# Prologue rework: residual load shared between ScalarE and VectorE, squares taken from PSUM, PE warm-up, reordered first norm

A Trainium2 kernel in raw Bass, reviewed for correctness before it was run.

## The reference

~~~python
import math
import jax, jax.numpy as jnp
from jax import lax
import numpy as np
D_MODEL = 1024
BATCH = 1
SEQ = 256
DEPTH = 2
DEC_BATCH = 8
DEC_SEQ = 8
PAST_LEN = 2048
PAGE_SIZE = 128
CHUNK = 128
D_A = D_MODEL // 2
CH_A = 128
G_A = D_A // CH_A
D_B = D_MODEL // 2
EXPAND_B = 128
H_B = D_B // EXPAND_B
DK_B = EXPAND_B
DV_B = D_B // H_B
HGRN_CHUNK = 64
SPLITS = [D_A, D_A, D_B, D_B, D_B, D_B, D_MODEL, D_MODEL]
IN_COLS = sum(SPLITS)
D_FF = ((8 * D_MODEL // 3 + 127) // 128) * 128
N_EXPERTS = 8
TOP_K = 2
N_DENSE = (DEPTH + 1) // 2
N_MOE = DEPTH // 2
EPS = 1e-6
kernel_name = "gmlp_hgrn2_gated_hybrid_step"
def rms_norm(x, g):
    xf = x.astype(jnp.float32)
    y = xf * lax.rsqrt(jnp.mean(xf * xf, axis=-1, keepdims=True) + EPS)
    return (y * g.astype(jnp.float32)).astype(x.dtype)
def layer_norm(x, g, b):
    xf = x.astype(jnp.float32)
    mu = jnp.mean(xf, axis=-1, keepdims=True)
    xc = xf - mu
    y = xc * lax.rsqrt(jnp.mean(xc * xc, axis=-1, keepdims=True) + EPS)
    return (y * g.astype(jnp.float32) + b.astype(jnp.float32)).astype(x.dtype)
def chunk_spatial_gate(u, v, w_s, b_s):
    bsz, L, _ = v.shape
    n = -(-L // CHUNK)
    pad = n * CHUNK - L
    vp = jnp.pad(v, ((0, 0), (0, pad), (0, 0))).reshape(bsz, n, CHUNK, G_A, CH_A)
    w = w_s * jnp.tril(jnp.ones((CHUNK, CHUNK), w_s.dtype))
    mixed = jnp.einsum('gts,bnsgc->bntgc', w, vp) + b_s.T[None, None, :, :, None]
    mixed = mixed.reshape(bsz, n * CHUNK, D_A)[:, :L]
    return u * mixed
def hgrn2_recurrence(q, logf, k, v, s0):
    bsz, L, H, _ = q.shape
    DV = v.shape[-1]
    C = math.gcd(L, HGRN_CHUNK)
    n = L // C
    def to_chunks(t):
        return t.reshape(bsz, n, C, H, t.shape[-1]).swapaxes(0, 1)
    causal = jnp.tril(jnp.ones((C, C), bool))[None, :, :, None, None]
    def step(S, inp):
        qc, gc, kc, vc = inp
        G = jnp.cumsum(gc, axis=1)
        o_inter = jnp.einsum('bthd,bhdv->bthv', qc * jnp.exp(G), S)
        decay = jnp.exp(jnp.where(causal, G[:, :, None] - G[:, None, :], -jnp.inf))
        scores = jnp.einsum('bthd,bshd,btshd->bhts', qc, kc, decay)
        o_intra = jnp.einsum('bhts,bshv->bthv', scores, vc)
        G_last = G[:, -1]
        k_dec = kc * jnp.exp(G_last[:, None] - G)
        S = jnp.exp(G_last)[..., None] * S + jnp.einsum('bshd,bshv->bhdv', k_dec, vc)
        return S, o_inter + o_intra
    S, o = lax.scan(step, s0, (to_chunks(q), to_chunks(logf), to_chunks(k), to_chunks(v)))
    return o.swapaxes(0, 1).reshape(bsz, L, H, DV), S
def token_mixer(xn, s0, lb, w_in, ln_v_g, ln_v_b, w_spatial, b_spatial, hgrn_norm_g,
                w_branch_a, w_branch_b, w_out):
    bsz, L, _ = xn.shape
    z = xn @ w_in
    cuts = list(np.cumsum(SPLITS)[:-1])
    u, v, q, fz, iz, gz, gate_a, gate_b = jnp.split(z, cuts, axis=-1)
    u = jax.nn.gelu(u, approximate=False)
    v = layer_norm(jax.nn.gelu(v, approximate=False), ln_v_g, ln_v_b)
    a = chunk_spatial_gate(u, v, w_spatial, b_spatial)
    logf = jnp.logaddexp(jnp.log(lb), jnp.log1p(-lb) + jax.nn.log_sigmoid(fz.astype(jnp.float32)))
    kf = -jnp.expm1(logf)
    qf = jax.nn.silu(q.astype(jnp.float32))
    shp = (bsz, L, H_B, DK_B)
    o, s_new = hgrn2_recurrence(qf.reshape(shp), logf.reshape(shp), kf.reshape(shp),
                                iz.astype(jnp.float32).reshape(bsz, L, H_B, DV_B), s0)
    o = o * lax.rsqrt(jnp.mean(o * o, axis=-1, keepdims=True) + EPS)
    o = o * hgrn_norm_g.astype(jnp.float32).reshape(H_B, DV_B)
    b = o.reshape(bsz, L, D_B).astype(xn.dtype) * jax.nn.silu(gz)
    merged = jax.nn.sigmoid(gate_a) * (a @ w_branch_a) + jax.nn.sigmoid(gate_b) * (b @ w_branch_b)
    return merged @ w_out, s_new, v
def swiglu(h, w_gate, w_up, w_down):
    return (jax.nn.silu(h @ w_gate) * (h @ w_up)) @ w_down
def moe_swiglu(h, router_w, w_gate, w_up, w_down):
    logits = (h @ router_w).astype(jnp.float32)
    top_v, top_i = lax.top_k(logits, TOP_K)
    gates = jax.nn.softmax(top_v, axis=-1)
    combine = jnp.sum(jax.nn.one_hot(top_i, N_EXPERTS, dtype=jnp.float32) * gates[..., None], axis=-2)
    combine = combine.astype(h.dtype)
    out = jnp.zeros_like(h)
    for e in range(N_EXPERTS):
        out = out + combine[..., e:e + 1] * swiglu(h, w_gate[e], w_up[e], w_down[e])
    return out
def trunk(x, s_in, collect_rows, params):
    (norm_mix_g, w_in, ln_v_g, ln_v_b, w_spatial, b_spatial, lower_bounds, hgrn_norm_g,
     w_branch_a, w_branch_b, w_out, norm_ffn_g, dense_w_gate, dense_w_up, dense_w_down,
     router_w, moe_w_gate, moe_w_up, moe_w_down, final_norm_g) = params
    lb_cum = jnp.cumsum(jax.nn.softmax(lower_bounds.astype(jnp.float32), axis=0), axis=0)
    lb_all = lb_cum - lb_cum[0:1]
    h = x
    states, rows = [], []
    for l in range(DEPTH):
        mix, s_new, v = token_mixer(rms_norm(h, norm_mix_g[l]), s_in[l], lb_all[l], w_in[l],
                                    ln_v_g[l], ln_v_b[l], w_spatial[l], b_spatial[l],
                                    hgrn_norm_g[l], w_branch_a[l], w_branch_b[l], w_out[l])
        h = h + mix
        hn = rms_norm(h, norm_ffn_g[l])
        if l % 2 == 0:
            i = l // 2
            h = h + swiglu(hn, dense_w_gate[i], dense_w_up[i], dense_w_down[i])
        else:
            i = l // 2
            h = h + moe_swiglu(hn, router_w[i], moe_w_gate[i], moe_w_up[i], moe_w_down[i])
        states.append(s_new)
        if collect_rows:
            rows.append(v)
    y = rms_norm(h, final_norm_g)
    new_rows = jnp.stack(rows) if collect_rows else None
    return y, jnp.stack(states), new_rows
def setup_inputs(seed: int = 0) -> dict:
    key = jax.random.key(seed)
    ks = jax.random.split(key, 24)
    f32 = jnp.float32
    def nrm(k, shape, scale):
        return jax.random.normal(k, shape, f32) * scale
    def gain(k, shape):
        return 1.0 + 0.05 * jax.random.normal(k, shape, f32)
    return {
        "x_prompt": nrm(ks[0], (BATCH, SEQ, D_MODEL), 1.0),
        "x_sample": nrm(ks[1], (DEC_BATCH, DEC_SEQ, D_MODEL), 1.0),
        "state_hgrn": nrm(ks[2], (DEPTH, DEC_BATCH, H_B, DK_B, DV_B), 0.5),
        "norm_mix_g": gain(ks[3], (DEPTH, D_MODEL)),
        "w_in": nrm(ks[4], (DEPTH, D_MODEL, IN_COLS), D_MODEL ** -0.5),
        "ln_v_g": gain(ks[5], (DEPTH, D_A)),
        "ln_v_b": nrm(ks[6], (DEPTH, D_A), 0.02),
        "w_spatial": nrm(ks[7], (DEPTH, G_A, CHUNK, CHUNK), CHUNK ** -0.5),
        "b_spatial": gain(ks[8], (DEPTH, G_A, CHUNK)),
        "lower_bounds": nrm(ks[9], (DEPTH, D_B), 0.5),
        "hgrn_norm_g": gain(ks[10], (DEPTH, D_B)),
        "w_branch_a": nrm(ks[11], (DEPTH, D_A, D_MODEL), D_A ** -0.5),
        "w_branch_b": nrm(ks[12], (DEPTH, D_B, D_MODEL), D_B ** -0.5),
        "w_out": nrm(ks[13], (DEPTH, D_MODEL, D_MODEL), D_MODEL ** -0.5),
        "norm_ffn_g": gain(ks[14], (DEPTH, D_MODEL)),
        "dense_w_gate": nrm(ks[15], (N_DENSE, D_MODEL, D_FF), D_MODEL ** -0.5),
        "dense_w_up": nrm(ks[16], (N_DENSE, D_MODEL, D_FF), D_MODEL ** -0.5),
        "dense_w_down": nrm(ks[17], (N_DENSE, D_FF, D_MODEL), D_FF ** -0.5),
        "router_w": nrm(ks[18], (N_MOE, D_MODEL, N_EXPERTS), D_MODEL ** -0.5),
        "moe_w_gate": nrm(ks[19], (N_MOE, N_EXPERTS, D_MODEL, D_FF), D_MODEL ** -0.5),
        "moe_w_up": nrm(ks[20], (N_MOE, N_EXPERTS, D_MODEL, D_FF), D_MODEL ** -0.5),
        "moe_w_down": nrm(ks[21], (N_MOE, N_EXPERTS, D_FF, D_MODEL), D_FF ** -0.5),
        "final_norm_g": gain(ks[22], (D_MODEL,)),
    }
def reference(x_prompt, x_sample, state_hgrn, norm_mix_g, w_in, ln_v_g, ln_v_b, w_spatial,
              b_spatial, lower_bounds, hgrn_norm_g, w_branch_a, w_branch_b, w_out, norm_ffn_g,
              dense_w_gate, dense_w_up, dense_w_down, router_w, moe_w_gate, moe_w_up,
              moe_w_down, final_norm_g):
    params = (norm_mix_g, w_in, ln_v_g, ln_v_b, w_spatial, b_spatial, lower_bounds, hgrn_norm_g,
              w_branch_a, w_branch_b, w_out, norm_ffn_g, dense_w_gate, dense_w_up, dense_w_down,
              router_w, moe_w_gate, moe_w_up, moe_w_down, final_norm_g)
    s_zero = jnp.zeros((DEPTH, x_prompt.shape[0], H_B, DK_B, DV_B), jnp.float32)
    y_prompt, s_prompt, _ = trunk(x_prompt, s_zero, False, params)
    y_sample, s_sample, v_rows = trunk(x_sample, state_hgrn.astype(jnp.float32), True, params)
    new_state_hgrn_prompt = s_prompt.astype(x_prompt.dtype)
    new_state_hgrn_sample = s_sample.astype(state_hgrn.dtype)
    new_state_chunk_v_sample = v_rows
    return (y_prompt, y_sample, new_state_hgrn_prompt, new_state_hgrn_sample, new_state_chunk_v_sample)
_drawn_inputs = setup_inputs
def setup_inputs(seed=0):
    import zlib
    import numpy as np
    out = dict(_drawn_inputs(seed))
    spreads = {}
    factors = {}
    for name, (base, spread) in spreads.items():
        noise = np.random.default_rng([zlib.crc32(name.encode()), seed]).standard_normal(out[name].shape)
        drawn = base * np.exp(spread * noise) if base else spread * noise
        out[name] = __import__('jax').numpy.asarray(drawn.astype(out[name].dtype))
    for name, factor in factors.items():
        out[name] = (out[name] * factor).astype(out[name].dtype)
    return out
~~~

## The kernel before

This version passed the check below.

Parts that the change does not touch are left out, as marked.

~~~python
import concourse.bass as bass
from concourse import mybir
from contextlib import ExitStack
def hybrid_trunk_program(nc, A, OUT):
    F = mybir.dt.float32
    R = mybir.dt.float32r
    I32 = mybir.dt.int32
    U32 = mybir.dt.uint32
    ALU = mybir.AluOpType
    ACT = mybir.ActivationFunctionType
    D = A["x_prompt"].shape[2]
    TP = A["x_prompt"].shape[1]
    NSEQ, LS = A["x_sample"].shape[0], A["x_sample"].shape[1]
    T = TP + NSEQ * LS
    LAYERS = A["w_in"].shape[0]
    KD = D // 128
    DA = A["ln_v_g"].shape[1]
    H = DA // 128
    FF = A["dense_w_gate"].shape[2]
    KF = FF // 128
    NE = A["router_w"].shape[2]
    TOK = [(0, 128), (128, 128), (256, 64)]
    NT = len(TOK)
    STAT = [(t0, 0) if sz == 128 else (t0 + sz - 128, 128 - sz) for t0, sz in TOK]
    CH = 64
    NPC = TP // CH
    PAIRS = TP // 128
    EPS = 1e-6
    LEVELS = [32, 16, 8, 4, 2, 1]
    COL = {"u": 0, "v": DA, "q": 2 * DA, "forget": 3 * DA, "value": 4 * DA, "out_gate": 5 * DA,
           "gate_a": 6 * DA, "gate_b": 6 * DA + D}
    CHUNK = 2048
    AHEAD = 3
    PIECE = CHUNK // 2
    RING = 2 * AHEAD
    BANKS = 4
# ... lines 37 to 63 left out
    MIX = [("forget", 0), ("forget", 1), ("q", 0), ("q", 1), ("value", 0), ("value", 1), ("v", 0), ("v", 1),
# ... lines 65 to 67 left out
    KCUT = [(0, 8), (8, 8), (16, KF - 16)]
    FFN = [(s, i) for i in range(KF // 2) for s in ("gate", "up")] + \
# ... lines 70 to 95 left out
    NDENSE = len(chunks)
    assert NDENSE % AHEAD == 0
    groups = [(512 * j, min(512, FF - 512 * j)) for j in range(-(-FF // 512))]
    ECH = []
# ... lines 100 to 106 left out
    NEC = len(ECH)
    assert NEC % AHEAD == 0
    NG = len(groups)
    closing = {(s, j): max(i for i, x in enumerate(ECH) if x[0] == s and x[1] == j)
               for s in ("gate", "up") for j in range(NG)}
    CAP = 128
    at = [-(-nc.sbuf_base // 32) * 32]
    def place(name, shape, dt=F, offset=None):
        size = 4
        for s in shape[1:]:
# ... lines 117 to 142 left out
    NROW = 2 * LAYERS * KD + 2 * LAYERS * H
# ... lines 144 to 165 left out
    BLOCKS = -(-T // CAP)
    NMORE = (BLOCKS - 1) * NE
# ... lines 168 to 180 left out
    V = later("value", [128, NT, DA], F, o); o += 4 * NT * DA
# ... lines 182 to 187 left out
    Z = later("level_product", [128, H, T], F, o); o += W5
    e_at = o
    E = later("level_decay", [128, H, T], F, o); o += W5
    Q = later("query", [128, H, T], F, o); o += W5
    k_at = o
    K = later("key", [128, H, T], F, o); o += W5
    g_at = o
    G = later("log_decay", [128, H, T], F, o); o += W5
    kdt = later("key_decayed_tok", [128, NT, DA], F, o)
    o += 4 * NT * DA
    QE = later("query_decayed", [128, H, T], F, o); o += W5
# ... lines 199 to 226 left out
    Y = later("expert_out", [128, D], F, m_at + 4 * D)
# ... lines 228 to 245 left out
    HN = nc.dram_tensor("normed_rows_kept", (T + CAP, D), F, kind="Internal").ap()
    SUM = nc.dram_tensor("sum_rows_kept", (T + CAP, D), F, kind="Internal").ap()
    ctx = ExitStack()
    bank = [ctx.enter_context(nc.psum_tensor(f"bank{i}", [128, 512], F)) for i in range(8)]
    def sem(name):
        return ctx.enter_context(nc.semaphore(name))
    raw_full = [sem(f"raw_full_{i}") for i in range(RING)]
    high_done = sem("high_done")
    low_done = sem("low_done")
    pe_mark = sem("pe_mark")
    act_emptied = sem("act_emptied")
    dve_emptied = sem("dve_emptied")
    act_link = sem("act_link")
    dve_link = sem("dve_link")
    pool_link = sem("pool_link")
    first_ready = sem("eps_ones_identity_ready")
    consts_ready = sem("other_constants_ready")
    x_in = [sem("x_prompt_in"), sem("x_sample_in")]
    rows_in = sem("param_rows_in")
    layer_in = sem("layer_params_in")
    router_in = sem("router_in")
    gfin_in = sem("final_gain_in")
    prm_psum = sem("param_columns_psum")
    prm_ready = sem("param_columns_ready")
    lb_exp = sem("lower_bound_exp")
    lb_ready = sem("lower_bound_ready")
    xt_psum = sem("x_transposed_psum")
    h_ready = sem("residual_ready")
    squared = sem("squared")
    summed = sem("square_summed")
    stat_psum = sem("mean_square_psum")
    root_ready = sem("root_ready")
    rinv_ready = sem("inverse_rms_ready")
    spread_psum = sem("inverse_rms_spread")
    xn_ready = sem("normed_ready")
    xh_ready = sem("moving_high_ready")
    xl_ready = sem("moving_low_ready")
    wst_psum = sem("spatial_transposed_psum")
    wst_ready = sem("spatial_transposed_ready")
    wsd_psum = sem("spatial_sample_psum")
    wsd_ready = sem("spatial_sample_ready")
    softplus_a = sem("softplus_forget_ready")
    logsig_ready = sem("key_argument_ready")
    bound_arg = sem("bound_argument_ready")
    softplus_b = sem("softplus_bound_ready")
    key_ready = sem("key_ready")
    cum_ready = sem("log_decay_ready")
    expg_ready = sem("decay_ready")
    qdec_ready = sem("query_decayed_ready")
# ... lines 295 to 372 left out
    MB = mark_after[-1]
    OUTS = [(t, hf_) for t in range(NT) for hf_ in range(2)]
    DOWN_BANK = 6
    KEEP_AT, CHOOSE_AT, INDEX_AT = 1, 1, 2
    LAST_TURN, ROWS_TURN = 1, 3
    NKEEP = 3
    ROW_BANK = [0, 1, 2, 3, 5, 6]
    NO = len(OUTS)
# ... lines 381 to 384 left out
        return range(c0 // 128, (c0 + cols) // 128)
    def any_extra(eng):
        eng.wait_ge(table_ready, 1)
        return eng.value_load(full[0:1, NMORE:NMORE + 1], min_val=0, max_val=1) > 0
    def extra_block(eng, n):
        more = eng.value_load(full[0:1, bass.ds(n, 1)], min_val=0, max_val=1)
        item = eng.value_load(items[0:1, bass.ds(n, 1)], min_val=0, max_val=NMORE) + NE
        return more > 0, item
    def extra_blocks(eng, run):
        with eng.If(any_extra(eng)):
            with eng.Fori(0, NMORE) as n:
                more, item = extra_block(eng, n)
                with eng.If(more):
                    run(item, n)
    def piece_width(c):
        return (chunks[c][1] * chunks[c][2] if c < NDENSE else width(c - NDENSE)) // 2
    def emptied_sem(by):
        return act_emptied if by == "act" else dve_emptied
    def base(L):
        return first_chunk[(L, "forget")]
    NLEV = len(LEVELS)
    GATES_AT, KEYS_AT, SUMS_AT, DECAYS_AT, DIAGONAL_AT, TURN_AT, SCORES_AT, LN_AT, MIX_AT = 2, 3, 4, 5, 6, 7, 7, 8, 10
    STATES_AT, OUT_AT, SAMPLE_AT, ONORM_AT, B_AT = 14, 15, 16, 20, 21
    SCORES = PAIRS + 1
    NSCORE = sum(SCORES if lv <= LS // 2 else PAIRS for lv in [0] + LEVELS)
    def score_count(L, li):
        return NSCORE * L + sum(SCORES if lv <= LS // 2 else PAIRS for lv in ([0] + LEVELS)[:li])
    def halves(X, lv, n):
        v = X[:, :, 0:n].rearrange("p h (b c) -> p h b c", c=2 * lv)
        return v[:, :, :, 0:lv], v[:, :, :, lv:2 * lv], v[:, :, :, lv - 1:lv].broadcast_to([128, H, n // (2 * lv), lv])
    def tokens_of(lv):
        return T if lv <= LS // 2 else TP
    P_MIX, P_FFN, P_LB, P_HG = 0, LAYERS * KD, 2 * LAYERS * KD, 2 * LAYERS * KD + LAYERS * H
    block = ctx.enter_context(nc.Block())
    @block.sync
    def _(sp):
        sp.dma_start(xt[:, 0:PAIRS, :], A["x_prompt"][0].rearrange("(t p) d -> p t d", p=128)).then_inc(x_in[0], 16)
        sp.dma_start(xt[0:64, PAIRS, :], A["x_sample"].rearrange("b j d -> (b j) d")).then_inc(x_in[1], 16)
        for n, (name, k) in enumerate((("norm_mix_g", KD), ("norm_ffn_g", KD), ("lower_bounds", H), ("hgrn_norm_g", H))):
            r = (P_MIX, P_FFN, P_LB, P_HG)[n]
            sp.dma_start(prow[r:r + LAYERS * k, :], A[name].rearrange("l (k p) -> (l k) p", p=128)).then_inc(rows_in, 16)
        for c, (src, kt, cols) in enumerate(chunks):
            for half in range(2):
# ... lines 428 to 441 left out
        with sp.Fori(0, NE) as e:
            load_expert(e, e)
        extra_blocks(sp, lambda item, n: load_expert(item, n % NE))
        for t in range(NT):
            sp.wait_ge(fout_ready, t + 1)
# ... lines 447 to 452 left out
    def _(pool):
# ... lines 454 to 464 left out
        nc.gpsimd.memset(ones[:], 1.0).then_inc(first_ready, 1)
        link(nc.gpsimd.memset(ident[:], 0.0))
        nc.gpsimd.affine_select(out=ident[:], in_=ident[:], compare_op=ALU.not_equal, fill=1.0, base=0,
                                pattern=[[-1, 128]], channel_multiplier=1).then_inc(first_ready, 1)
        pool.wait_ge(first_ready, 3)
        link(nc.gpsimd.affine_select(out=upper[:], in_=ones[:], compare_op=ALU.is_ge, fill=0.0, base=0,
                                     pattern=[[1, 128]], channel_multiplier=-1))
        link(nc.gpsimd.iota(iota[:], pattern=[[1, 128]], base=0, channel_multiplier=0,
                            allow_small_or_imprecise_dtypes=True))
        link(nc.gpsimd.iota(own_row[:], pattern=[[0, 1]], base=T, channel_multiplier=1,
                            allow_small_or_imprecise_dtypes=True))
        link(nc.gpsimd.iota(tok_back[:], pattern=[[128, NT]], base=-T, channel_multiplier=1,
                            allow_small_or_imprecise_dtypes=True))
        link(nc.gpsimd.memset(lmask[:], 0))
        link(nc.gpsimd.affine_select(out=lmask[:, 0, :], in_=lmask[:, 0, :], compare_op=ALU.not_equal, fill=1.0, base=0,
# ... lines 480 to 496 left out
        nc.gpsimd.tensor_copy(r8[:].rearrange("p (b t) -> p b t", t=LS),
                              ident[0:LS, 0:LS].unsqueeze(1).broadcast_to([LS, NSEQ, LS])).then_inc(consts_ready, 1)
        def load_s0(L, hd):
            pool.dma_start(s0[hd][:], A["state_hgrn"][L, :, hd].rearrange("b p v -> p b v")).then_inc(s0_in[hd], 16)
# ... lines 501 to 548 left out
        def gather():
            pool.indirect_dma_start(out=xrow[:], out_offset=None, in_=HN,
                                    in_offset=bass.IndirectOffsetOnAxis(ap=idx[:, 0:1], axis=0)).then_inc(xrow_in, 16)
        def scatter_add():
            pool.indirect_dma_start(out=SUM, out_offset=bass.IndirectOffsetOnAxis(ap=idx_s[:, 0:1], axis=0), in_=Y[:],
                                    in_offset=None, compute_op=ALU.add).then_inc(y_added, 16)
        def extra(item, n):
            chosen = pool.snap(pool.to_reg(item + 1))
# ... lines 557 to 574 left out
        pool.wait_ge(y_added, 16 * (NKEEP + NE))
        extra_blocks(pool, extra)
        for t, (t0, sz) in enumerate(TOK):
            pool.dma_start(acc[0:sz, t, :], SUM[t0:t0 + sz]).then_inc(acc_in[t], 16)
    @block.scalar
    def _(act):
        links = [0]
        fn = nc.scalar.activation
        def link(ins):
            links[0] += 1
            ins.then_inc(act_link, 1)
            act.wait_ge(act_link, links[0])
        def split_high(c, half):
            n = piece_width(c)
            p = 2 * c + half
            act.wait_ge(raw_full[p % RING], 16 * (p // RING + 1))
            if p >= RING:
                act.wait_ge(pe_mark, mark_after[p - RING])
            fn(whi[:, p % RING, 0:n], raw[:, p % RING, 0:n], ACT.Copy).then_inc(high_done, 1)
        def square(n, j):
            if n == 0:
                act.wait_ge(h_ready, j + 1)
            else:
                L, sec = (n - 1) // 2, ("w_out", "down")[(n - 1) % 2]
                act.wait_ge(dve_emptied, tile[(L, sec, j)][3])
            if 8 * n + j >= 2:
                act.wait_ge(summed, KD * n + j - 1)
            fn(sq[:, j % 2, :], h[:, j, :], ACT.Square).then_inc(squared, 1)
        def norm(n, parts=True):
            act.wait_ge(stat_psum, n + 1)
            if n:
                act.wait_ge(xn_ready, KD * n)
            fn(rcol[:], bank[4][:, 0:NT], ACT.Sqrt, bias=eps_t[:], scale=1.0 / D).then_inc(root_ready, 1)
            if parts:
                for j in range(KD):
                    act.wait_ge(xn_ready, KD * n + j + 1)
                    fn(xh[:, j, :], xn[:, j, :], ACT.Copy).then_inc(xh_ready, 1)
        def empties(L, sec, j, out, f, psz=128, cols=T, scale=1.0):
            b, mark = tile[(L, sec, j)][0:2]
            act.wait_ge(pe_mark, mark)
            fn(out, bank[b][0:psz, 0:cols], f, scale=scale).then_inc(act_emptied, 1)
        nc.scalar.preload_act_table(ACT.Sqrt)
        act.wait_ge(first_ready, 3)
        for j in range(KD):
            square(0, j)
        split_high(0, 0)
        split_high(0, 1)
        norm(0)
        for c in range(1, AHEAD):
            split_high(c, 0)
            split_high(c, 1)
        act.wait_ge(lb_ready, 1)
        link(fn(lbt[:, 3], lbt[:, 0], ACT.Abs))
        link(fn(lbt[:, 3], lbt[:, 3], ACT.Exp, scale=-1.0))
        fn(lbt[:, 4], lbt[:, 3], ACT.Ln, bias=1.0).then_inc(lb_exp, 1)
        for L in range(LAYERS):
            if L:
                norm(2 * L)
            for i, (sec, part) in enumerate(MIX):
                c = base(L) + i
                split_high(c + AHEAD, 0)
                if SAMPLE_AT < i <= SAMPLE_AT + H:
                    hd = i - SAMPLE_AT - 1
                    act.wait_ge(s0_ready, H * L + hd + 1)
                    if hd >= 2:
                        act.wait_ge(ostat_psum, H * L + hd - 1)
                    fn(sq[:, hd % 2, :], Q[:, hd], ACT.Square).then_inc(osq_ready, 1)
                if i == B_AT:
                    for hd in range(H):
                        act.wait_ge(b_ready, H * L + hd + 1)
                        fn(bhi[:, hd], Q[:, hd], ACT.Copy).then_inc(b_high, 1)
                if sec == "forget":
                    for j in (2 * part, 2 * part + 1):
                        empties(L, sec, j, G[:, j, :], ACT.Copy)
                elif sec == "q":
                    for j in (2 * part, 2 * part + 1):
                        empties(L, sec, j, Q[:, j, :], ACT.Silu)
                elif sec == "value" and part == 1:
                    for j, (_, sz) in enumerate(TOK):
                        empties(L, sec, j, V[0:sz, j, :], ACT.Copy, sz, DA)
                elif sec == "v" and part == 1:
                    if L:
# ... lines 657 to 684 left out
                if sec == "w_out":
                    for j in (2 * part, 2 * part + 1):
                        square(2 * L + 1, j)
                split_high(c + AHEAD, 1)
                if i == GATES_AT:
                    act.wait_ge(act_emptied, tile[(L, "forget", H - 1)][3])
# ... lines 691 to 711 left out
                if i == TURN_AT:
                    for j, (_, sz) in enumerate(TOK):
                        act.wait_ge(kdt_psum, NT * L + j + 1)
                        fn(kdt[0:sz, j, :], bank[4 + j][0:sz, :], ACT.Copy).then_inc(kdt_ready, 1)
                if SCORES_AT <= i + 1 < SCORES_AT + NLEV:
                    li = i + 1 - SCORES_AT
# ... lines 718 to 720 left out
                if MIX_AT <= i < MIX_AT + H:
                    g = i - MIX_AT
                    act.wait_ge(a_ready, H * L + g + 1)
                    fn(ahi[:, g], u[:, g], ACT.Copy).then_inc(a_high, 1)
                if i == OUT_AT:
                    for hd in range(H):
                        act.wait_ge(o_psum, H * L + hd + 1)
                        fn(Q[:, hd, :], bank[4 + hd][:, 0:T], ACT.Copy).then_inc(o_ready, 1)
                if i == ONORM_AT:
                    act.wait_ge(ostat_psum, H * (L + 1))
                    sums = bank[7][:, 0:H * NT].rearrange("p (h t) -> p h t", t=NT)
                    fn(orc[:], sums, ACT.Sqrt, bias=eps_t[:], scale=1.0 / 128).then_inc(oroot_ready, 1)
                if sec == "branch_b":
                    for j in range(4 * part, 4 * part + 4):
                        act.wait_ge(merged_ready, KD * L + j + 1)
                        fn(xh[:, j, :], xn[:, j, :], ACT.Copy, scale=0.5).then_inc(merged_high, 1)
            if L % 2 == 0:
                norm(2 * L + 1)
# ... lines 739 to 742 left out
                for i, (sec, part) in enumerate(FFN):
# ... lines 744 to 754 left out
                    if sec == "up":
                        for j in (0, 1):
                            act.wait_ge(dve_emptied, tile[(L, "up", 2 * part + j)][3])
                            fn(fh[:, 2 * part + j, :], hf[:, j, :], ACT.Copy).then_inc(hid_high, 1)
        norm(2 * LAYERS - 1, parts=False)
        act.wait_ge(pstate_out, 16 * LAYERS)
# ... lines 761 to 763 left out
        for n, (t, hf_) in enumerate(OUTS):
            act.wait_ge(sum_psum, n + 1)
            fn(acc[0:TOK[t][1], t, 512 * hf_:512 * hf_ + 512], bank[ROW_BANK[n]][0:TOK[t][1], :], ACT.Copy).then_inc(
                sum_done, 1)
        act.wait_ge(lgt_psum, 1)
        fn(lgt[:], bank[7][0:NE, 0:T], ACT.Copy).then_inc(lgt_ready, 1)
        for n, (t, hf_) in enumerate(OUTS):
            act.wait_ge(hn_psum, n + 1)
            fn(hn[0:TOK[t][1], t, 512 * hf_:512 * hf_ + 512], bank[ROW_BANK[n]][0:TOK[t][1], :], ACT.Copy).then_inc(
                y_ready, 1)
        act.wait_ge(y_ready, NO)
# ... lines 775 to 779 left out
        def expert_in_high(item):
            for hh in range(2):
                act.wait_ge(xg_psum, 2 * item + hh + 1)
                fn(xeh[:, 4 * hh:4 * hh + 4, :], bank[hh][:], ACT.Copy).then_inc(xg_high, 1)
        def hidden_high(item, j):
            ts = group_tiles(j)
            act.wait_ge(het_psum, NG * item + j + 1)
            fn(heh[:, ts[0]:ts[-1] + 1, :], bank[4 + j % 2][:, 0:128 * len(ts)], ACT.Copy).then_inc(heh_ready, 1)
        def high_of(item, i, half):
            n = piece_width(NDENSE + i % NEC)
            p = 2 * i + half
            act.wait_ge(raw_full[p % RING], 16 * (2 * NEC // RING) * item + 16 * (2 * NDENSE // RING + p // RING + 1))
            act.wait_ge(pe_mark, 2 * NEC * item + (MB + p - RING + 1))
            fn(whi[:, p % RING, 0:n], raw[:, p % RING, 0:n], ACT.Copy).then_inc(high_done, 1)
        def chunk(item, i, last, ahead):
            if i + AHEAD < last:
# ... lines 796 to 812 left out
            if i == NEC - 1:
                act.wait_ge(pe_mark, 2 * NEC * item + (MB + 2 * NEC))
                act.wait_ge(kept, item + 1)
                for hh in range(2):
                    fn(Y[:, 512 * hh:512 * hh + 512], bank[DOWN_BANK + hh][:], ACT.Copy, scale=gate_s[:, 0:1]).then_inc(
                        y_ready, 1)
        def extra(item, n):
# ... lines 820 to 826 left out
        with act.Fori(0, NE - 1) as e:
            for i in range(NEC):
                chunk(e, i, 2 * NEC, True)
        for i in range(NEC):
            chunk(NE - 1, i, NEC, False)
# ... lines 832 to 836 left out
    def _(dve):
        links = [0]
        v = nc.vector
        def link(ins):
            links[0] += 1
            ins.then_inc(dve_link, 1)
            dve.wait_ge(dve_link, links[0])
        def split_low(c, half):
            n = piece_width(c)
            p = 2 * c + half
            dve.wait_ge(high_done, p + 1)
            v.tensor_tensor(wlo[:, p % RING, 0:n], raw[:, p % RING, 0:n],
                            whi[:, p % RING, 0:n].bitcast(F), ALU.subtract).then_inc(low_done, 1)
        def add_square(n, j):
            dve.wait_ge(squared, KD * n + j + 1)
            if j == 0:
                if n:
                    dve.wait_ge(stat_psum, n)
                v.tensor_copy(ssum[:], sq[:, 0, :]).then_inc(summed, 1)
            else:
                dve.wait_ge(summed, KD * n + j)
                v.tensor_tensor(ssum[:], ssum[:], sq[:, j % 2, :], ALU.add).then_inc(summed, 1)
        def norm(n, parts=True):
            col = (P_FFN if n % 2 else P_MIX) + KD * (n // 2)
            dve.wait_ge(root_ready, n + 1)
            v.reciprocal(rcol[:], rcol[:]).then_inc(rinv_ready, 1)
            dve.wait_ge(spread_psum, n + 1)
            for j in range(KD + 1):
                if j < KD:
                    v.scalar_tensor_tensor(out=xn[:, j, :], in0=h[:, j, :], scalar=prm[:, col + j:col + j + 1],
                                           in1=bank[4][:, 0:T], op0=ALU.mult, op1=ALU.mult).then_inc(xn_ready, 1)
                if j and parts:
                    dve.wait_ge(xh_ready, KD * n + j)
                    v.tensor_tensor(xl[:, j - 1, :], xn[:, j - 1, :], xh[:, j - 1, :].bitcast(F),
                                    ALU.subtract).then_inc(xl_ready, 1)
        def waits_tile(L, sec, j):
            b, mark, _, _, _ = tile[(L, sec, j)]
            dve.wait_ge(pe_mark, mark)
            return bank[b]
        def add_residual(L, sec, j):
            b = waits_tile(L, sec, j)
            v.tensor_tensor(h[:, j, :], h[:, j, :], b[:, 0:T], ALU.add).then_inc(dve_emptied, 1)
        dve.wait_ge(prm_psum, 1)
        v.tensor_copy(prm[:], bank[7][:, 0:NROW]).then_inc(prm_ready, 1)
        for j in range(KD):
            dve.wait_ge(xt_psum, j + 1)
            v.tensor_copy(h[:, j, :], bank[j % 4][:, 0:T]).then_inc(h_ready, 1)
            if j:
                add_square(0, j - 1)
        add_square(0, KD - 1)
        split_low(0, 0)
        split_low(0, 1)
        dve.wait_ge(prm_ready, 1)
        v.tensor_tensor(lbt[:, 0], prm[:, P_LB + H:P_LB + 2 * H], prm[:, P_LB:P_LB + H], ALU.subtract).then_inc(lb_ready, 1)
        norm(0)
        for c in range(1, AHEAD):
            split_low(c, 0)
            split_low(c, 1)
        dve.wait_ge(lb_exp, 1)
        dve.wait_ge(lb_ready, 1)
        link(v.scalar_tensor_tensor(out=lbt[:, 1], in0=lbt[:, 0], scalar=0.0, in1=lbt[:, 4], op0=ALU.min,
                                    op1=ALU.subtract))
        v.tensor_tensor(lbt[:, 2], lbt[:, 1], lbt[:, 0], ALU.subtract).then_inc(lb_ready, 1)
        for L in range(LAYERS):
            if L:
                norm(2 * L)
            def b_low_part(hd, L=L):
                dve.wait_ge(b_high, H * L + hd + 1)
                v.tensor_tensor(blo[:, hd], Q[:, hd], bhi[:, hd].bitcast(F), ALU.subtract).then_inc(b_low, 1)
            def merged_low_part(j, L=L):
                dve.wait_ge(merged_high, KD * L + j + 1)
                v.scalar_tensor_tensor(out=xl[:, j, :], in0=xn[:, j, :], scalar=0.5, in1=xh[:, j, :].bitcast(F),
                                       op0=ALU.mult, op1=ALU.subtract).then_inc(merged_low, 1)
            for i, (sec, part) in enumerate(MIX):
                c = base(L) + i
                split_low(c + AHEAD, 0)
                if sec == "branch_a":
                    for j in range(4 * part, 4 * part + 4):
# ... lines 915 to 933 left out
                if i == KEYS_AT:
# ... lines 935 to 938 left out
                    if L:
                        for j in range(H):
                            ins = v.tensor_scalar(Z[:, j], Z[:, j], lbt[:, 0, j:j + 1], None, ALU.subtract)
                        ins.then_inc(bound_arg, 1)
                if i == SUMS_AT:
                    dve.wait_ge(logsig_ready, L + 1)
                    if L:
# ... lines 946 to 948 left out
                        for j in range(H):
                            link(v.tensor_scalar(Z[:, j], Z[:, j], lbt[:, 1, j:j + 1], None, ALU.add))
                    for j in range(H):
                        v.tensor_tensor_scan(G[:, j], smask[:], Z[:, j], 0.0, ALU.mult, ALU.add).then_inc(cum_ready, 1)
# ... lines 953 to 1150 left out
        link(v.tensor_scalar(slot[:, 0:PAIRS], slot[:, 0:PAIRS], -1.0, None, ALU.add))
        v.tensor_scalar(slot[0:64, PAIRS], slot[0:64, PAIRS], -1.0, None, ALU.add).then_inc(shift_done, 1)
        def choose(item, e, shifts=1):
            dve.wait_ge(shift_done, shifts)
# ... lines 1155 to 1186 left out
        def low_of(item, i, half):
# ... lines 1188 to 1190 left out
            v.tensor_tensor(wlo[:, p % RING, 0:n], raw[:, p % RING, 0:n],
                            whi[:, p % RING, 0:n].bitcast(F), ALU.subtract).then_inc(low_done, 1)
        def chunk(item, i, last, ahead, e=None):
            if i + AHEAD < last:
                low_of(item, i + AHEAD, 0)
# ... lines 1196 to 1229 left out
        with dve.Fori(0, NE - 1) as e:
            for i in range(NEC):
                chunk(e, i, 2 * NEC, True)
        for i in range(NEC):
            chunk(NE - 1, i, NEC, False)
        with dve.If(any_extra(dve)):
            with dve.Fori(1, BLOCKS) as b:
                dve.wait_ge(pick_ready, NE)
                dve.wait_ge(shift_done, b)
                v.tensor_scalar(slot[:], slot[:], -float(CAP), None, ALU.add).then_inc(shift_done, 1)
                with dve.Fori(0, NE) as e:
                    more, item = extra_block(dve, b * NE + e - NE)
# ... lines 1242 to 1258 left out
        for t, (_, sz) in enumerate(TOK):
# ... lines 1260 to 1264 left out
            v.scalar_tensor_tensor(out=acc[0:sz, t], in0=acc[0:sz, t], scalar=rf[0:sz, t:t + 1], in1=gfin[0:sz],
                                   op0=ALU.mult, op1=ALU.mult).then_inc(fout_ready, 1)
    @block.tensor
    def _(pe):
        mm = nc.tensor.matmul
        def opens(L, sec, t):
            b, _, _, _, prev = tile[(L, sec, t)]
            if prev:
                pe.wait_ge(emptied_sem(tile[prev][2]), tile[prev][3])
            return bank[b]
        def products(L, sec, c, tiles, first, last, mh, ml, k0=0, ready=None, between=None):
            _, kt, cols = chunks[c]
            for half in range(2):
# ... lines 1278 to 1294 left out
        def row_products(L, sec, c, part):
            for half in range(2):
                p = 2 * c + half
                pe.wait_ge(low_done, p + 1)
                for t, (t0, sz) in enumerate(TOK):
                    b = opens(L, sec, t) if part == 0 and half == 0 else bank[tile[(L, sec, t)][0]]
                    for q in range(2):
                        w = slice(q * DA, (q + 1) * DA)
                        kk = 4 * part + 2 * half + q
                        mm(b[0:sz, :], xh[:, kk, t0:t0 + sz], whi[:, p % RING, w], start=kk == 0, stop=False)
                        mm(b[0:sz, :], xh[:, kk, t0:t0 + sz], wlo[:, p % RING, w], start=False, stop=False)
                        ins = mm(b[0:sz, :], xl[:, kk, t0:t0 + sz], whi[:, p % RING, w], start=False, stop=kk == KD - 1)
                    if part == 1 and half or t == NT - 1:
                        ins.then_inc(pe_mark, 1)
        def mean_square(n, meanwhile=None):
            pe.wait_ge(summed, KD * (n + 1))
            for t, (s0_, _) in enumerate(STAT):
                ins = mm(bank[4][:, t:t + 1], ssum[:, s0_:s0_ + 128], ones[:, 0:1], start=True, stop=True)
            ins.then_inc(stat_psum, 1)
            if meanwhile:
                meanwhile()
            pe.wait_ge(rinv_ready, n + 1)
            for t, (t0, sz) in enumerate(TOK):
                r = slice(STAT[t][1], 128)
                ins = mm(bank[4][:, t0:t0 + sz], rcol[r, t:t + 1].broadcast_to([sz, 128]), ident[r, r],
                         start=True, stop=True)
            ins.then_inc(spread_psum, 1)
        pe.wait_ge(first_ready, 3)
        pe.wait_ge(rows_in, 64)
        nc.tensor.transpose(bank[7][:, 0:NROW], prow[:], ident[0:NROW, 0:NROW]).then_inc(prm_psum, 1)
        pe.wait_ge(x_in[0], 16)
        pe.wait_ge(x_in[1], 16)
        for j in range(KD):
            if j >= 4:
                pe.wait_ge(h_ready, j - 3)
            for t, (t0, sz) in enumerate(TOK):
                ins = nc.tensor.transpose(bank[j % 4][:, t0:t0 + sz], xt[0:sz, t, 128 * j:128 * j + 128],
                                          ident[0:sz, 0:sz])
            ins.then_inc(xt_psum, 1)
        mean_square(0)
        pe.wait_ge(h_ready, KD)
        for L in range(LAYERS):
            if L:
                mean_square(2 * L)
            ns = 2 * L
            def normed(k, ns=ns):
                pe.wait_ge(xh_ready, KD * ns + k + 1)
                pe.wait_ge(xl_ready, KD * ns + k + 1)
            def spread_out(L=L):
                pe.wait_ge(orinv_ready, L + 1)
                for hd in range(H):
                    for t, (t0, sz) in enumerate(TOK):
                        r = slice(STAT[t][1], 128)
                        ins = mm(bank[4 + hd][:, t0:t0 + sz], orc[r, hd, t:t + 1].broadcast_to([sz, 128]),
                                 ident[r, r], start=True, stop=True)
                    ins.then_inc(ospread_psum, 1)
            for i, (sec, part) in enumerate(MIX):
                c = base(L) + i
                if sec in ("value", "v"):
                    row_products(L, sec, c, part)
                elif sec == "branch_a":
                    products(L, sec, c, range(4 * part, 4 * part + 4), True, True, ahi, alo,
                             ready=lambda k: (pe.wait_ge(a_low, H * L + k + 1)))
                elif sec == "branch_b":
                    products(L, sec, c, range(4 * part, 4 * part + 4), True, True, bhi, blo,
                             ready=lambda k: (pe.wait_ge(b_low, H * L + k + 1)))
                elif sec == "w_out":
                    products(L, sec, c, (2 * part, 2 * part + 1), True, True, xh, xl,
                             ready=lambda k: (pe.wait_ge(merged_low, KD * L + k + 1)))
                else:
                    products(L, sec, c, (2 * part, 2 * part + 1), True, True, xh, xl,
                             ready=normed if i == 0 else None, between=spread_out if i == B_AT else None)
                if i == 0:
                    pe.wait_ge(layer_in, 64 * (L + 1))
                    pe.wait_ge(prm_ready, 1)
                    if L:
                        pe.wait_ge(b_ready, H * L)
                    for g in range(H):
                        ins = nc.tensor.transpose(bank[7][:, 128 * g:128 * g + 128], wsp[:, g, :], ident[:])
                    ins.then_inc(wst_psum, 1)
                if i == 1:
                    pe.wait_ge(wst_ready, L + 1)
                    pe.wait_ge(consts_ready, 1)
                    for g in range(H):
                        ins = mm(bank[7][0:64, 64 * g:64 * g + 64], r8[:],
                                 wst[0:LS, g, 0:LS].unsqueeze(1).broadcast_to([LS, NSEQ, LS]), start=True, stop=True)
                    ins.then_inc(wsd_psum, 1)
                if i == TURN_AT:
                    pe.wait_ge(kdec_ready, L + 1)
                    pe.wait_ge(score_ready, score_count(L, 1))
                    for t, (t0, sz) in enumerate(TOK):
                        for hd in range(H):
                            ins = nc.tensor.transpose(bank[4 + t][0:sz, 128 * hd:128 * hd + 128],
                                                      Z[:, hd, t0:t0 + sz], ident[:])
                        ins.then_inc(kdt_psum, 1)
                if i == DIAGONAL_AT or SCORES_AT < i <= SCORES_AT + NLEV:
# ... lines 1391 to 1401 left out
                    for p in range(SCORES if lv <= LS // 2 else PAIRS):
                        t0, sz = TOK[p]
                        for hd in range(H):
                            ins = mm(bank[4 + p][0:sz, sz * hd:sz * hd + sz], lhs[:, hd, t0:t0 + sz],
                                     rhs[:, hd, t0:t0 + sz], start=True, stop=True)
                        ins.then_inc(score_psum, 1)
                if MIX_AT <= i < MIX_AT + H:
# ... lines 1409 to 1414 left out
                    for t, (t0, sz) in enumerate(TOK):
                        w = wst[:, g, :] if t < PAIRS else wsd[:, g, :]
                        ins = mm(bank[7][:, t0:t0 + sz], vn[0:sz, t, 128 * g:128 * g + 128], w, start=True, stop=True)
                    ins.then_inc(mix_psum, 1)
                if i == STATES_AT:
# ... lines 1420 to 1428 left out
                if i == OUT_AT:
                    pe.wait_ge(state_ready, NPC * (L + 1))
                    for hd in range(H):
# ... lines 1432 to 1435 left out
                        for n in range(1, NPC):
                            S = (S12 if n - 1 < 2 else S34)[:, (n - 1) % 2]
                            mm(b[:, CH * n:CH * n + CH], S[:, hd], QE[:, hd, CH * n:CH * n + CH], start=False, stop=False)
                        mm(b[:, TP:T], V[0:64, PAIRS, cs], scs[:, hd, :], start=False, stop=True).then_inc(o_psum, 1)
                if SAMPLE_AT <= i < SAMPLE_AT + H:
                    hd = i - SAMPLE_AT
# ... lines 1442 to 1463 left out
            if L % 2 == 0:
# ... lines 1465 to 1469 left out
                for i, (sec, part) in enumerate(FFN):
                    c = first_chunk[(L, "gate")] + i
                    if sec == "down":
                        k0, kt = KCUT[part % 3]
                        t = 2 * (part // 3)
                        products(L, sec, c, (t, t + 1), part % 3 == 0, part % 3 == 2, fh, fl, k0=k0,
                                 ready=lambda k, k0=k0: pe.wait_ge(hid_low, k0 + k + 1))
                    else:
                        products(L, sec, c, (2 * part, 2 * part + 1), True, True, xh, xl,
# ... lines 1479 to 1586 left out
_OUTS = {"y_prompt": (1, 256, 1024), "y_sample": (8, 8, 1024), "prompt_state": (2, 1, 4, 128, 128),
         "sample_state": (2, 8, 4, 128, 128), "v_rows": (2, 8, 8, 512)}
def kernel(**inputs):
# ... lines 1590 to 1594 left out
    for name, a in inputs.items():
        arrays["in_" + name] = np.ascontiguousarray(a)
        ins[name] = nc.dram_tensor("in_" + name, a.shape, mybir.dt.float32, kind="ExternalInput").ap()
    for name, shape in _OUTS.items():
        outs[name] = nc.dram_tensor("out_" + name, shape, mybir.dt.float32, kind="ExternalOutput").ap()
# ... lines 1600 to 1603 left out
~~~

## The change

The change shortens the start of the kernel, up to the first normalised activations. ScalarE squares the transposed input directly from PSUM instead of waiting for the SBUF copy. The copies into `h` are divided, with even columns on VectorE and odd columns on ScalarE, each with its own semaphore. Warm-up transposes keep the PE busy while the input arrives, and the parameter transpose, the second half of the first weight split and the lower-bound subtraction move off the critical path.

~~~diff
--- before.py
+++ after.py
@@ -269,9 +269,10 @@
     prm_ready = sem("param_columns_ready")
     lb_exp = sem("lower_bound_exp")
     lb_ready = sem("lower_bound_ready")
     xt_psum = sem("x_transposed_psum")
-    h_ready = sem("residual_ready")
+    h_ready = sem("residual_even_ready")
+    h_odd = sem("residual_odd_ready")
     squared = sem("squared")
     summed = sem("square_summed")
     stat_psum = sem("mean_square_psum")
     root_ready = sem("root_ready")
@@ -402,8 +403,9 @@
         return act_emptied if by == "act" else dve_emptied
     def base(L):
         return first_chunk[(L, "forget")]
     NLEV = len(LEVELS)
+    WARM = 20
     GATES_AT, KEYS_AT, SUMS_AT, DECAYS_AT, DIAGONAL_AT, TURN_AT, SCORES_AT, LN_AT, MIX_AT = 2, 3, 4, 5, 6, 7, 7, 8, 10
     STATES_AT, OUT_AT, SAMPLE_AT, ONORM_AT, B_AT = 14, 15, 16, 20, 21
     SCORES = PAIRS + 1
     NSCORE = sum(SCORES if lv <= LS // 2 else PAIRS for lv in [0] + LEVELS)
@@ -592,20 +594,22 @@
                 act.wait_ge(pe_mark, mark_after[p - RING])
             fn(whi[:, p % RING, 0:n], raw[:, p % RING, 0:n], ACT.Copy).then_inc(high_done, 1)
         def square(n, j):
             if n == 0:
-                act.wait_ge(h_ready, j + 1)
+                act.wait_ge(xt_psum, j + 1)
             else:
                 L, sec = (n - 1) // 2, ("w_out", "down")[(n - 1) % 2]
                 act.wait_ge(dve_emptied, tile[(L, sec, j)][3])
             if 8 * n + j >= 2:
                 act.wait_ge(summed, KD * n + j - 1)
-            fn(sq[:, j % 2, :], h[:, j, :], ACT.Square).then_inc(squared, 1)
-        def norm(n, parts=True):
+            fn(sq[:, j % 2, :], h[:, j, :] if n else bank[j % 4][:, 0:T], ACT.Square).then_inc(squared, 1)
+        def norm(n, parts=True, after_root=None):
             act.wait_ge(stat_psum, n + 1)
             if n:
                 act.wait_ge(xn_ready, KD * n)
             fn(rcol[:], bank[4][:, 0:NT], ACT.Sqrt, bias=eps_t[:], scale=1.0 / D).then_inc(root_ready, 1)
+            if after_root:
+                after_root()
             if parts:
                 for j in range(KD):
                     act.wait_ge(xn_ready, KD * n + j + 1)
                     fn(xh[:, j, :], xn[:, j, :], ACT.Copy).then_inc(xh_ready, 1)
@@ -616,11 +620,12 @@
         nc.scalar.preload_act_table(ACT.Sqrt)
         act.wait_ge(first_ready, 3)
         for j in range(KD):
             square(0, j)
+            if j % 2:
+                fn(h[:, j, :], bank[j % 4][:, 0:T], ACT.Copy).then_inc(h_odd, 1)
         split_high(0, 0)
-        split_high(0, 1)
-        norm(0)
+        norm(0, after_root=lambda: split_high(0, 1))
         for c in range(1, AHEAD):
             split_high(c, 0)
             split_high(c, 1)
         act.wait_ge(lb_ready, 1)
@@ -855,12 +860,14 @@
                 v.tensor_copy(ssum[:], sq[:, 0, :]).then_inc(summed, 1)
             else:
                 dve.wait_ge(summed, KD * n + j)
                 v.tensor_tensor(ssum[:], ssum[:], sq[:, j % 2, :], ALU.add).then_inc(summed, 1)
-        def norm(n, parts=True):
+        def norm(n, parts=True, after_inverse=None):
             col = (P_FFN if n % 2 else P_MIX) + KD * (n // 2)
             dve.wait_ge(root_ready, n + 1)
             v.reciprocal(rcol[:], rcol[:]).then_inc(rinv_ready, 1)
+            if after_inverse:
+                after_inverse()
             dve.wait_ge(spread_psum, n + 1)
             for j in range(KD + 1):
                 if j < KD:
                     v.scalar_tensor_tensor(out=xn[:, j, :], in0=h[:, j, :], scalar=prm[:, col + j:col + j + 1],
@@ -875,21 +882,23 @@
             return bank[b]
         def add_residual(L, sec, j):
             b = waits_tile(L, sec, j)
             v.tensor_tensor(h[:, j, :], h[:, j, :], b[:, 0:T], ALU.add).then_inc(dve_emptied, 1)
-        dve.wait_ge(prm_psum, 1)
-        v.tensor_copy(prm[:], bank[7][:, 0:NROW]).then_inc(prm_ready, 1)
         for j in range(KD):
-            dve.wait_ge(xt_psum, j + 1)
-            v.tensor_copy(h[:, j, :], bank[j % 4][:, 0:T]).then_inc(h_ready, 1)
+            if j % 2 == 0:
+                dve.wait_ge(xt_psum, j + 1)
+                v.tensor_copy(h[:, j, :], bank[j % 4][:, 0:T]).then_inc(h_ready, 1)
             if j:
                 add_square(0, j - 1)
         add_square(0, KD - 1)
+        dve.wait_ge(prm_psum, 1)
+        v.tensor_copy(prm[:], bank[7][:, 0:NROW]).then_inc(prm_ready, 1)
         split_low(0, 0)
-        split_low(0, 1)
         dve.wait_ge(prm_ready, 1)
+        dve.wait_ge(h_ready, KD // 2)
+        dve.wait_ge(h_odd, KD // 2)
+        norm(0, after_inverse=lambda: split_low(0, 1))
         v.tensor_tensor(lbt[:, 0], prm[:, P_LB + H:P_LB + 2 * H], prm[:, P_LB:P_LB + H], ALU.subtract).then_inc(lb_ready, 1)
-        norm(0)
         for c in range(1, AHEAD):
             split_low(c, 0)
             split_low(c, 1)
         dve.wait_ge(lb_exp, 1)
@@ -1319,21 +1328,25 @@
                 ins = mm(bank[4][:, t0:t0 + sz], rcol[r, t:t + 1].broadcast_to([sz, 128]), ident[r, r],
                          start=True, stop=True)
             ins.then_inc(spread_psum, 1)
         pe.wait_ge(first_ready, 3)
-        pe.wait_ge(rows_in, 64)
-        nc.tensor.transpose(bank[7][:, 0:NROW], prow[:], ident[0:NROW, 0:NROW]).then_inc(prm_psum, 1)
+        for j in range(WARM):
+            nc.tensor.transpose(bank[5][:, 0:128], ident[:], ident[:])
         pe.wait_ge(x_in[0], 16)
         pe.wait_ge(x_in[1], 16)
         for j in range(KD):
             if j >= 4:
-                pe.wait_ge(h_ready, j - 3)
+                pe.wait_ge(squared, j - 3)
+                pe.wait_ge(h_odd if j % 2 else h_ready, (j - 4) // 2 + 1)
             for t, (t0, sz) in enumerate(TOK):
                 ins = nc.tensor.transpose(bank[j % 4][:, t0:t0 + sz], xt[0:sz, t, 128 * j:128 * j + 128],
                                           ident[0:sz, 0:sz])
             ins.then_inc(xt_psum, 1)
+        pe.wait_ge(rows_in, 64)
+        nc.tensor.transpose(bank[7][:, 0:NROW], prow[:], ident[0:NROW, 0:NROW]).then_inc(prm_psum, 1)
         mean_square(0)
-        pe.wait_ge(h_ready, KD)
+        pe.wait_ge(h_ready, KD // 2)
+        pe.wait_ge(h_odd, KD // 2)
         for L in range(LAYERS):
             if L:
                 mean_square(2 * L)
             ns = 2 * L
~~~

## The check

The check is the build for the chip, then a run in the instruction-level simulator with its race detector on. The run must end, and the outputs must be finite and agree with the reference within bounds. The ways it can end:

A. it passes
B. a data race: two accesses to the same memory (SBUF, PSUM or DRAM) that nothing orders, a PSUM bank conflict among them
C. a semaphore race: a wait that different increments can meet, or an increment or clear that is not ordered with a wait and can change what the wait sees
D. deadlock or hang: instructions wait on each other for ever, whether the build finds the cycle, the simulator stops, or the run times out
E. NaN or inf turns up in an output or on the way
F. wrong values: finite, but they differ from the reference by more than the check allows
G. a read of memory that was never written or still holds another tile's data, or an access out of bounds
H. the build refuses the kernel: no space, an operand or instruction that the hardware rules do not allow, or a check of the builder such as low-precision accumulation
I. the chip stops the program with an error

## The review, before the run

**Banks 0–3 during the input transposes (most risk).** PE fills `bank[j % 4]` and raises `xt_psum` to j+1. ScalarE now waits `act.wait_ge(xt_psum, j + 1)` and reads `bank[j % 4][:, 0:T]` for the Square.

For even j, VectorE waits `dve.wait_ge(xt_psum, j + 1)` and reads the same 320 columns of the same bank for `h`. The same increment releases both engines, and no semaphore orders one read against the other.

At j = 0 neither engine has any other wait at this point, so the two reads should start almost together. At j = 2, 4 and 6 ScalarE also waits `summed >= j - 1`, which comes from earlier VectorE work. It is not the VectorE copy of column j, so those pairs are unordered too.

Before the change, Square read `h` from SBUF after `h_ready`, so only VectorE touched these banks. The Trainium skill's PSUM page states that a ScalarE read and a VectorE read of one bank and quadrant at the same time collide, even with no write involved. The values read are harmless by ordinary read/read logic, so the outcome depends on whether the detector applies the bank rule to two reads. No line in the code closes this.

For odd j both reads are on ScalarE, in queue order, so there is no conflict.

**Reuse of banks 0–3.** For j ≥ 4, PE waits `squared >= j - 3`, which means Square j−4 is done. It also waits `(j - 4) // 2 + 1` on the right copy semaphore:
- j=4 needs `h_ready` 1.
- j=5 needs `h_odd` 1.
- j=6 needs `h_ready` 2.
- j=7 needs `h_odd` 2.

Each count names the copy of column j−4. Before the layer products PE waits 4 on each semaphore, and `summed >= 8` carries all eight squares. This is safe.

**Deadlock.** ScalarE square j needs VectorE add j−2, and VectorE add j needs square j. PE transposes 4 to 7 need only columns 0 to 3. VectorE at j=6 waits `xt_psum` 7, which needs `h_odd` 1, `h_ready` 2 and `squared` 3, all available earlier. There is no cycle.

In `norm(0)`, ScalarE issues the root before `split_high(0, 1)`. VectorE takes the reciprocal before `split_low(0, 1)`, which waits `high_done` 2. PE needs only `rinv_ready`. This also closes.

The first `lb_ready` now follows VectorE's `norm(0)`. ScalarE waits for it only after its own `norm(0)` and the remaining splits, so the order is consistent. An unseen wait for `h_ready` at 8 would hang, since the semaphore now ends at 4. All visible uses were converted.

**`h`.** Even and odd slices have one writer each. VectorE waits 4 on both semaphores before the normalisation reads `h`.

**`sq`, `ssum`, `rcol`.** The two-slot wait on `summed`, the chain of adds and the root/reciprocal handshake are unchanged in count.

**Parameters.** `prow` is transposed after x. `prm_psum` still gates the VectorE copy, and `prm_ready` gates the norm. Bank 7 is next written after `prm_ready`.

**Warm-up.** Twenty fp32 transposes of `ident` go to `bank[5]` after `first_ready` 3. Only PE touches that bank then. The next visible writes to it are PE writes in program order with `start=True` or transposes.

**Semaphores.** `h_ready` is incremented only by VectorE and `h_odd` only by ScalarE, so no wait can be met by mixed producers.

**Shapes and numerics.** Every one of the 320 columns on 128 partitions is written before it is read. Copies are fp32, and Square sees the same values as before.

The place that deserves the least trust is the even-column pair: Square from `bank[j % 4]` beside VectorE's `tensor_copy` from that bank.

Chances: A 40, B 50, C 2, D 4, E 0.5, F 1, G 1, H 1, I 0.5.

Forecast: B.

## The result

The version failed with a data race.

~~~text
PsumBankConflict: PSUM bank conflict (core 0): Activation READ(bank0) and the earlier DVE READ(bank0) both use PSUM bank 0, partitions 0-31, and nothing orders them: the earlier instruction is DVE instruction #1 and engine Activation is only synchronized with DVE instructions through #0. Two engines may not access one 2048-byte PSUM bank within the same 32-partition quadrant at the same time, reads included and whether or not their bytes overlap (here partitions 0-127 on DVE and 0-127 on Activation): the bank is one single-ported RAM per partition and the hardware does not arbitrate. On trn2 the NEFF runs to completion and NRT reports TRAINIUM_NC_ERROR_TYPE_PSUM_COLLISION (NRT_EXEC_COMPLETED_WITH_ERR, code 1004), a colliding read can return corrupted data and a colliding Activation or DVE write is mostly dropped; measured for every pairing of a PE write, an Activation read or write and a DVE read or write in one block, clean across quadrants and across banks. Order the two with a semaphore wait, or put them on different banks. (neuron-cc's scheduler fences such pairs, in a pass concourse does not run; Tile serializes the accesses to each PSUM bank.)
Prior Instruction I-4105 : DVE TensorCopy wait:S[x_transposed_psum]>=1 out=[dt.float32@residual_52_set:[[2560, 128], [1, 320]]] in=[dt.float32@bank0_set:[[512, 128], [1, 320]]]  update:S[residual_even_ready]++1
Current Instruction I-1786 : ACT Activation wait:S[x_transposed_psum]>=1 out=[dt.float32@squares_76_set:[[640, 128], [1, 320]]] in=[dt.float32@bank0_set:[[512, 128], [1, 320]], 0, 1, 0] func=ActivationFunctionType.Square  update:S[squared]++1
~~~

## The repair

A later version passed the same check. Against the failing version:

~~~diff
--- before.py
+++ after.py
@@ -589,25 +589,28 @@
         def split_high(c, half):
             n = piece_width(c)
             p = 2 * c + half
             act.wait_ge(raw_full[p % RING], 16 * (p // RING + 1))
             if p >= RING:
                 act.wait_ge(pe_mark, mark_after[p - RING])
             fn(whi[:, p % RING, 0:n], raw[:, p % RING, 0:n], ACT.Copy).then_inc(high_done, 1)
         def square(n, j):
             if n == 0:
-                act.wait_ge(xt_psum, j + 1)
+                if j % 2:
+                    act.wait_ge(xt_psum, j + 1)
+                else:
+                    act.wait_ge(h_ready, j // 2 + 1)
             else:
                 L, sec = (n - 1) // 2, ("w_out", "down")[(n - 1) % 2]
                 act.wait_ge(dve_emptied, tile[(L, sec, j)][3])
             if 8 * n + j >= 2:
                 act.wait_ge(summed, KD * n + j - 1)
-            fn(sq[:, j % 2, :], h[:, j, :] if n else bank[j % 4][:, 0:T], ACT.Square).then_inc(squared, 1)
+            fn(sq[:, j % 2, :], bank[j % 4][:, 0:T] if n == 0 and j % 2 else h[:, j, :], ACT.Square).then_inc(squared, 1)
         def norm(n, parts=True, after_root=None):
             act.wait_ge(stat_psum, n + 1)
             if n:
                 act.wait_ge(xn_ready, KD * n)
             fn(rcol[:], bank[4][:, 0:NT], ACT.Sqrt, bias=eps_t[:], scale=1.0 / D).then_inc(root_ready, 1)
             if after_root:
                 after_root()
             if parts:
                 for j in range(KD):
@@ -1329,19 +1332,20 @@
                          start=True, stop=True)
             ins.then_inc(spread_psum, 1)
         pe.wait_ge(first_ready, 3)
         for j in range(WARM):
             nc.tensor.transpose(bank[5][:, 0:128], ident[:], ident[:])
         pe.wait_ge(x_in[0], 16)
         pe.wait_ge(x_in[1], 16)
         for j in range(KD):
             if j >= 4:
-                pe.wait_ge(squared, j - 3)
+                if j % 2:
+                    pe.wait_ge(squared, j - 3)
                 pe.wait_ge(h_odd if j % 2 else h_ready, (j - 4) // 2 + 1)
             for t, (t0, sz) in enumerate(TOK):
                 ins = nc.tensor.transpose(bank[j % 4][:, t0:t0 + sz], xt[0:sz, t, 128 * j:128 * j + 128],
                                           ident[0:sz, 0:sz])
             ins.then_inc(xt_psum, 1)
         pe.wait_ge(rows_in, 64)
         nc.tensor.transpose(bank[7][:, 0:NROW], prow[:], ident[0:NROW, 0:NROW]).then_inc(prm_psum, 1)
         mean_square(0)
         pe.wait_ge(h_ready, KD // 2)
~~~

## Which parts matter

Each of these was run through the same check:

- only the part of the repair at lines 598 to 598 (from `act.wait_ge(xt_psum, j + 1)`) of the failing version: passed the check
- only the part of the repair at lines 604 to 604 (from `fn(sq[:, j % 2, :], h[:, j, :] if n else bank[j % 4][:, 0:T], ACT.Squa`) of the failing version: read memory that it had not written, or went out of bounds ("RuntimeError: Attempt to read data for sbuf tensor residual_52 (id: 9) accessed memory that's uninitialized")
- only the part of the repair at lines 1338 to 1338 (from `pe.wait_ge(squared, j - 3)`) of the failing version: failed with a data race, as before

## Why

**The fault.** Two engines read the same PSUM bank on the strength of the same semaphore value, and nothing orders one read against the other. For even columns VectorE runs:

- `dve.wait_ge(xt_psum, j + 1)`
- `v.tensor_copy(h[:, j, :], bank[j % 4][:, 0:T]).then_inc(h_ready, 1)`

For n = 0 ScalarE runs:

- `act.wait_ge(xt_psum, j + 1)`
- a Square whose input is `h[:, j, :] if n else bank[j % 4][:, 0:T]`

**The reported pair.** Both instructions in the message wait on `x_transposed_psum` at 1, so they belong to j = 0 and `bank[0]`. The parameter copy was moved later, so this `tensor_copy` is now the first instruction VectorE issues, which fits "DVE instruction #1". At j = 0 ScalarE has waited on nothing that VectorE raises: the wait on `summed` starts only at `8 * n + j >= 2`. Hence "only synchronized with DVE instructions through #0". Both reads cover 128 partitions, so every quadrant of the bank is shared.

The version before had no such pair. Square waited for `h_ready` and read `h` in SBUF, so VectorE alone read these banks during the input transposes.

**Later even columns.** These have the same gap by the code. VectorE's order is copy 0, add 0, copy 2, add 1, add 2, copy 4, add 3, add 4, copy 6. ScalarE waits `summed >= j - 1`, which is add 0, add 2 and add 4 for j = 2, 4 and 6. Each is the add just before the copy in question, so the copy itself stays unordered. The tool printed only the j = 0 pair.

Odd columns are safe, since ScalarE does both reads of banks 1 and 3.

**What removes it.** The part runs decide:

- **Line 598 alone passed.** Even squares wait `act.wait_ge(h_ready, j // 2 + 1)`, and `h_ready` is raised by VectorE's copy of that column. ScalarE's read of the bank now follows VectorE's. This is a real semaphore order on VectorE's copy itself, so it cures the fault rather than silencing the check.
- **Line 604 alone failed in another way.** Taking even squares from `h` removes the shared bank, but the wait is still on `xt_psum` and not on the copy into `h`. ScalarE can then read `h` before VectorE writes it, and the tool reported `residual_52` as uninitialised. This operand change needs a wait on the copy, such as the one at 598.
- **Line 1338 alone failed with a data race as before.** It drops PE's wait on `squared` for even j. That suits the full repair, where even squares no longer read the bank. It orders nothing between ScalarE and VectorE.

During the input transposes of the full repair, banks 0 and 2 are read only by VectorE and banks 1 and 3 only by ScalarE, because j and `j % 4` have the same parity. For the check, the wait at 598 is sufficient without the other two.

**What is not involved.** The repaired version passed with the warm-up transposes, the later parameter transpose, the reordered first norm and the split `h_ready`/`h_odd` counts as they stand.

**Not settled.** No timing is shown, so the gain from 604 and 1338 is unknown. Line 598 with 1338 but without 604 was not run. By the code it would let PE refill `bank[0]` at j = 4 without a direct wait on Square 0.

## On a chip

Yes, it could do harm. The Trainium skill's PSUM page reports that a ScalarE read overlapping a VectorE read in one bank and quadrant raised `PSUM_COLLISION` with status 1004 on trn2, with colliding readers mostly getting wrong data. Whether these two reads overlap in time on a given run is not shown; the equal wait value at j = 0 makes it likely.

## The review in hindsight

The forecast of B was right, and it named the pair that the tool reported. The deciding step was "The same increment releases both engines, and no semaphore orders one read against the other", followed by the check that `summed >= j - 1` comes from earlier VectorE work and not from the copy of column j.

There is one real flaw. The review said "The values read are harmless by ordinary read/read logic" and let the outcome hang on whether the detector applies the bank rule to two reads, leaving 40 for a pass. The PSUM page it leaned on also says that colliding reads mostly return wrong data, so ordinary read/read logic does not hold for a PSUM bank. The numerics line "Square sees the same values as before" rests on the same assumption.

## What to carry to other kernels

When a change makes an engine read PSUM directly instead of an SBUF copy, list every engine that now touches the same 32-partition quadrant of that bank and find what orders each two, such as a semaphore wait, reads against reads included. Two waits on the same producer value order each reader after the producer, not the readers against each other. Look for a wait that chains the second reader on the first one's completion, or for separate banks. Either way, check that whatever refills a bank still waits for every reader of it, and when the operand moves to another buffer, check that the reader waits on that buffer's producer.
